# A change to a kernel

A Trainium2 kernel in raw Bass. Each change is traced through the code before it is run; then its result is given, and at the end why.

## The inputs

From the reference program:

~~~python
D_MODEL = 1024
BATCH = 1
SEQ = 1024
DEPTH = 2
GRID_W = 64
EPS = 1e-6
A_HEADS = 8
A_HEAD_DIM = D_MODEL // 16
A_WIDTH = A_HEADS * A_HEAD_DIM
CONV_WIDTH = 3
B_GROUPS = 4
B_GROUP_DIM = D_MODEL // 8
B_WIDTH = B_GROUPS * B_GROUP_DIM
EVEN_IN = 4 * A_WIDTH + 2 * B_WIDTH
EVEN_MIX = A_WIDTH + B_WIDTH
HEAD_DIM = 128
N_HEADS = D_MODEL // HEAD_DIM
N_KV_HEADS = N_HEADS // 4
Q_WIDTH = N_HEADS * HEAD_DIM
KV_WIDTH = N_KV_HEADS * HEAD_DIM
ODD_IN = 2 * Q_WIDTH + 2 * KV_WIDTH
ROPE_THETA = 10000.0
Q_BLOCK = 128
N_EVEN = (DEPTH + 1) // 2
N_ODD = DEPTH // 2
DEPTH_2 = 1
D_MIX = 2 * D_MODEL
D_POOL = D_MIX // 2
D_MLSTM = D_MIX - D_POOL
POOL_WINDOWS = (2, 4, 8, 16)
N_POOL_GROUPS = len(POOL_WINDOWS)
POOL_GROUP_DIM = D_POOL // N_POOL_GROUPS
N_HEADS_2 = 4
HEAD_DIM_2 = D_MLSTM // N_HEADS_2
QKV_BLOCK = 4
N_QKV_BLOCKS = D_MLSTM // QKV_BLOCK
CONV_WIDTH_2 = 5
CHUNK = 128
N_DIRS = 2
NEG_INF = -1e30
_drawn_inputs = setup_inputs
def setup_inputs(seed=0):
    out = dict(first_inputs(seed))
    for name, value in second_inputs(seed + 1).items():
        if name != "x":
            out[name + "_2"] = value
    return out
def setup_inputs(seed=0):
    import zlib
    import numpy as np
    out = dict(_drawn_inputs(seed))
    spreads = {}
    factors = {'norm_odd': 8.0, 'q_gain': 8.0, 'k_gain': 8.0, 'conv_b_2': 4.996}
    for name, (base, spread) in spreads.items():
        noise = np.random.default_rng([zlib.crc32(name.encode()), seed]).standard_normal(out[name].shape)
        drawn = base * np.exp(spread * noise) if base else spread * noise
        out[name] = __import__('jax').numpy.asarray(drawn.astype(out[name].dtype))
    for name, factor in factors.items():
        out[name] = (out[name] * factor).astype(out[name].dtype)
    return out
~~~

## The kernel

This version passes the check below. Parts that the changes do not touch are left out, as marked.

~~~python
from contextlib import ExitStack
import numpy as np
import concourse.bass as bass
from concourse import mybir
P = 128
S = 1024
D = 1024
KT = D // P
HALF = 512
EPS = 1e-6
F32 = mybir.dt.float32
F32R = mybir.dt.float32r
# ... lines 13 to 17 left out
HEADS, KV_HEADS = 8, 2
GROUP = HEADS // KV_HEADS
QT = S // P
# ... lines 21 to 46 left out
    def link(instruction, semaphore=None):
        semaphore = step if semaphore is None else semaphore
        instruction.then_inc(semaphore, 1)
        count[id(semaphore)] = count.get(id(semaphore), 0) + 1
        eng.wait_ge(semaphore, count[id(semaphore)])
# ... lines 52 to 55 left out
def build(nc, x_t, weight_units, channel_params, ident_in, dft_d, dft_s, rope, edge, block_mask,
          qkv_blocks, gate_w, gate_b, pool_w, reset_mask, out):
    ctx = ExitStack()
    with ctx:
        def sem(name):
            return ctx.enter_context(nc.semaphore(name))
# ... lines 62 to 73 left out
        at = [-(-nc.sbuf_base // 32) * 32]
        def keep(name, shape, dt=F32):
            tensor = nc.alloc_sbuf_tensor_at(name, shape, dt, offset=at[0])
            size = 4
            for n in shape[1:]:
                size *= n
            at[0] += -(-size // 32) * 32
            assert at[0] <= nc.sbuf_usable_end, name
            return tensor
# ... lines 83 to 95 left out
        op_start = at[0]
        op_hi = keep("op_hi", [P, KT, S], F32R)
        op_lo = keep("op_lo", [P, KT, S], F32R)
        phase_start = at[0]
        opb_hi = keep("opb_hi", [P, KT, S], F32R)
        opb_lo = keep("opb_lo", [P, KT, S], F32R)
        opb_raw = nc.alloc_sbuf_tensor_at("opb_raw", [P, KT, S], F32, offset=phase_start + 4 * S * KT)
        rest_start = at[0]
        xa = keep("xa", [P, KT, S])
        sq_a = keep("sq_a", [P, 2, S])
        acc_a = keep("acc_a", [P, S])
        rstd_start = nc.sbuf_usable_end // 32 * 32 - 4 * S
        assert at[0] <= rstd_start
        rstd_a = nc.alloc_sbuf_tensor_at("rstd_a", [P, S], F32, offset=rstd_start)
        at[0] = phase_start
        y_a = keep("y_a", [P, 2, S])
        tab_d = keep("tab_d", [P, 2, 2 * P])
        tab_s = keep("tab_s", [P, 2, RADIX, P])
        spec = keep("spec", [P, RADIX, 2 * P])
        parts = keep("parts", [P, RADIX, P])
        fold = keep("fold", [P, RADIX, P])
        bu = keep("bu", [P, RADIX, P])
        ax_sb = keep("ax_sb", [P, S])
        cv = ax_sb
        u_pad = keep("u_pad", [P, S + 2])
        sz_b = keep("sz_b", [P, S])
        stage_y = keep("stage_y", [P, 3, S])
        assert at[0] <= rest_start
# ... lines 124 to 131 stand in the diff
        rope_sb = keep("rope_sb", [P, 2, S])
        sz_q = keep("sz_q", [P, 2, S])
        y_b = keep("y_b", [P, 2, S])
        assert at[0] <= phase_start
# ... lines 136 to 143 stand in the diff
        stat_b = keep("stat_b", [P, 2, 4])
        assert at[0] <= rstd_start
        at[0] = rest_start
        xc = keep("xc", [P, KT, S])
        sq_c = keep("sq_c", [P, 2, S])
        acc_c = keep("acc_c", [P, S])
        acc_g = keep("acc_g", [P, S])
        gw_eff = keep("gw_eff", [P, 2 * KT, 16])
        edge_sb = keep("edge_sb", [P, 4, 2, PAD])
        gb_sb = keep("gb_sb", [16, 1])
        rstd_c, rstd_g = acc_c, acc_g
        at[0] = op_start + 4 * S * (2 * KT - 4)
        bdt = keep("bdt", [P, 3 * KT, P])
        gw_sb = keep("gw_sb", [P, 3 * KT, 16])
        blocks_d = keep("blocks_d", [P, 3, KT, 4])
        bmask_d = keep("bmask_d", [P, 32])
        assert at[0] <= phase_start
        at[0] = phase_start
        u_rows = keep("u_rows", [P, KT, S + 4])
        c_rows = keep("c_rows", [P, KT, S])
        conv_acc = keep("conv_acc", [P, 2, S + 2 * PAD])
        pool_pad = keep("pool_pad", [P, S + 2 * PAD])
        pooled = keep("pooled", [P, 2, S])
        sz_p = keep("sz_p", [P, S])
        y_d_start = at[0]
        y_d = keep("y_d", [P, 2, S])
        pw_sb = keep("pw_sb", [P, 2, 2, MD])
        gate_rows = keep("gate_rows", [16, S])
        at[0] = op_start
# ... lines 173 to 177 left out
        assert at[0] <= op_start + 4 * S * (2 * KT - 2)
        at[0] = op_start + 4 * S * (2 * KT - 2)
        mz_sb = keep("mz_sb", [P, 2, S])
        assert at[0] <= phase_start
        h_tok = [nc.alloc_sbuf_tensor_at(f"h_tok{h}", [P, CH, MD], F32, offset=phase_start + 8 * h * S)
                 for h in range(MH)]
        at[0] = phase_start + 4 * KT * (2 * S + 4)
# ... lines 185 to 195 left out
        rows_start = at[0]
        i_row = keep("i_row", [36, S])
        f_row = keep("f_row", [36, S])
        assert at[0] <= y_d_start
        at[0] = phase_start + 4 * KT * (2 * S + 4)
        b_row = keep("b_row", [36, S])
        a_row = keep("a_row", [36, S])
        at[0] = y_d_start + 4 * 2 * S
# ... lines 204 to 209 left out
        at[0] = rows_start
        g_rows = keep("g_rows", [32, S])
        at[0] = rows_start
        v_tok = keep("v_tok", [P, 2, CH, VE])
        at[0] += 4 * NDIR * MD
        assert at[0] >= max(phase_start + 4 * S * 3 * KT, y_d_start + 4 * 2 * S)
        bm_b = keep("bm_b", [P, NDIR, S])
        out_e = keep("out_e", [P, 2, S])
        at[0] = op_start
        o_hi = keep("o_hi", [P, 2 * KT, S], F32R)
        assert at[0] == phase_start
        xf = keep("xf", [P, KT, S])
        out_last = nc.alloc_sbuf_tensor_at("out_last", [P, 2, S], F32, offset=at[0] + 4 * S * (2 * KT - 2))
# ... lines 223 to 226 left out
        pair = [ctx.enter_context(nc.psum_tensor(f"pair{i}", [P, S], F32)) for i in range(2)]
# ... lines 228 to 255 left out
        q_scaled, z_scaled = sem("q_scaled"), sem("z_scaled")
        raw_ready = sem("raw_ready")
        qhi_ready, q_ready = sem("qhi_ready"), sem("q_ready")
# ... lines 259 to 261 left out
        p_ready, t_done, pt_hi_ready, pt_ready = sem("p_ready"), sem("t_done"), sem("pt_hi_ready"), sem("pt_ready")
        pv_done, yq_done = sem("pv_done"), sem("yq_done")
# ... lines 264 to 280 left out
        kw_ready, upd_done, state_ready, acp_ready, h_done = (
            sem("kw_ready"), sem("upd_done"), sem("state_ready"), sem("acp_ready"), sem("h_done"))
        ht_read = sem("ht_read")
        bn_ready, rh_ready, ln_done, ht_done = sem("bn_ready"), sem("rh_ready"), sem("ln_done"), sem("ht_done")
        bd_made, m_done, num_done, shift_ready, skip_ready = (
            sem("bd_made"), sem("m_done"), sem("num_done"), sem("shift_ready"), sem("skip_ready"))
        mz_in = [sem(f"mz_in{i}") for i in range(2)]
        out_made, out_stored = sem("out_made"), [sem(f"out_stored{i}") for i in range(2)]
        def last_unit(job):
            return job if job < BASE[5] else BASE[5] + Y3_UNITS.index((job - BASE[5], 1))
        def wait_job(eng, job):
            eng.wait_ge(unit_done, last_unit(job) + 1)
        OP0 = {"even": 0, "y1": KT, "odd": 2 * KT, "y2": 3 * KT, "in": 4 * KT, "y3": 5 * KT}
        UNIT0 = {"even": BASE[0], "y1": BASE[1], "odd": BASE[2], "y2": BASE[3], "in": BASE[4], "y3": BASE[5]}
        Y0 = {"y1": 0, "y2": KT, "y3": 2 * KT}
        Y_DRAM = {"y1": y1_dram, "y2": y2_dram, "y3": y3_dram}
        THROUGH = {"y1": KT - 2, "y2": KT - 1, "y3": 2 * KT - 2}
        STORED = {"y1": (0, 0), "y2": (3, 3), "y3": (7, 6)}
        def stored(layer, n):
            return 16 * (STORED[layer][n % 2] + n // 2 + 1)
        def back(layer, k):
            before = {"y1": 0, "y2": int(k < THROUGH["y1"]),
                      "y3": int(k % KT < THROUGH["y1"]) + int(k % KT < THROUGH["y2"])}[layer]
            return 16 * (before + k // KT + 1)
        def out_buffer(h):
            return out_e if h < LAST else out_last
        def side_bank(h, n):
            if h >= 1:
# ... lines 309 to 314 stand in the diff
            if h >= 1 or n in (0, 2):
                return aux[:, 0:S]
            return pair[0][:, :] if n == 5 else aux[:, S:2 * S]
        SCORES_AT = 8
        DECAY_AT = {1: (0, 3), 2: (3, 6), 3: (6, 9), 4: (9, 12), 5: (12, 15), 6: (15, 16)}
        LAST = MH - 1
        STATS_AT = {0: (0, 1), 1: (2,), 2: (3,), 3: (4, 5), 4: (6, 7)}
        FACTOR_AT = [7] * LAST + [2]
        LN_AT = [{8: (0, 1, 2), 9: (3, 4, 5), 10: (6, 7)}] * LAST + [{4: (0, 1, 2), 5: (3, 4, 5), 6: (6, 7)}]
        SKIP_AT = [(10, 11)] * LAST + [(6, 7)]
        TURN_AT = [(11, 13)] * LAST + [(7, 9)]
        SHIFT_AT = [8] * LAST + [3]
        GAIN_AT = [(12, 14)] * LAST + [(8, 10)]
        EARLY_HI = {0: 0, 1: 1, 8: 2, 9: 3, 13: 4, 14: 5}
        ROWS_AT = 2
        block = ctx.enter_context(nc.Block())
        @block.sync
        def _(sp):
            loaded = [0]
            def weights_to(n):
                for u in range(loaded[0], min(n, UNITS)):
                    if u >= 3:
                        sp.wait_ge(w_split, u - 2)
                    if u == 0:
                        sp.dma_start(w_raw[:, 0, 0:HALF], weight_units[0][:, 0:HALF]).then_inc(w_first, 16)
                        sp.dma_start(xa[:, 0, :], x_t[0]).then_inc(x_loaded[0], 16)
                        sp.dma_start(w_raw[:, 0, HALF:S], weight_units[0][:, HALF:S]).then_inc(w_loaded[0], 16)
                        continue
# ... lines 343 to 356 left out
                sp.dma_start(xa[:, k, :], x_t[k]).then_inc(x_loaded[k], 16)
                if k == 1:
                    weights_to(2)
            weights_to(3)
            sp.dma_start(ident[:, :], ident_in).then_inc(consts, 16)
            sp.dma_start(tab_d[:, :, :], dft_d).then_inc(tables_in, 16)
            sp.dma_start(tab_s[:, :, :, :], dft_s).then_inc(tables_in, 16)
            for j in range(AB):
                weights_to(6 * j + 9)
                store_y("y1", 2 * j, y_a)
                store_y("y1", 2 * j + 1, y_a)
                if j == 2:
                    sp.wait_ge(rstd_ready, 1)
                    for k in range(THROUGH["y1"]):
                        sp.wait_ge(y_stored[k % 2], stored("y1", k))
                        sp.dma_start(y1_in[k], y1_dram[k]).then_inc(y_in[k], 16)
            weights_to(BASE[2] + 3)
            for k in range(KT):
                sp.wait_ge(x_done, k + 1)
                sp.dma_start(x1_dram[k], xa[:, k, :]).then_inc(x_stored, 16)
            sp.wait_ge(unit_done, BASE[2])
            sp.dma_start(rope_sb[:, :, :], rope).then_inc(rope_in, 16)
            for h in range(HEADS):
                weights_to(min(BASE[2] + 11 + 2 * h, BASE[3] + 3))
                store_y("y2", h, y_b)
                if h == HEADS - 2:
                    sp.wait_ge(unit_done, BASE[3])
                    for k in range(THROUGH["y2"]):
                        load_y("y2", k, opb_raw, KT)
                    sp.wait_ge(s_done, QT * HEADS)
                    for k in range(KT):
                        sp.dma_start(xc[:, k, :], x1_dram[k]).then_inc(x_loaded[k], 16)
            weights_to(BASE[3] + 4)
            sp.wait_ge(op_ready, OP0["y2"] + KT)
            sp.dma_start(blocks_d[:, :, :, :], qkv_blocks[1]).then_inc(consts_d, 16)
            sp.dma_start(bmask_d[:, :], block_mask).then_inc(consts_d, 16)
            sp.dma_start(gw_sb[:, :, :], gate_w).then_inc(consts_d, 16)
            sp.dma_start(gb_sb[:, :], gate_b).then_inc(consts_d, 16)
            sp.dma_start(edge_sb[:, :, :, :], edge).then_inc(consts_d, 16)
            for k in range(KT):
                weights_to(BASE[3] + 5 + k)
                sp.wait_ge(x_done, KT + k + 1)
                sp.dma_start(x2_dram[k], xc[:, k, :]).then_inc(x_stored, 16)
            sp.wait_ge(rstd_ready, 4)
            sp.dma_start(r_dram, rstd_c[:, :]).then_inc(r_stored, 16)
            for g in range(2):
                sp.dma_start(pw_sb[:, g, :, :], pool_w[g]).then_inc(pw_loaded[g], 16)
            for g in range(4):
                weights_to(BASE[4] + 15 + 4 * g)
                store_y("y3", 2 * g, y_d)
                store_y("y3", 2 * g + 1, y_d)
                if g + 2 < 4:
                    sp.dma_start(pw_sb[:, g % 2, :, :], pool_w[g + 2]).then_inc(pw_loaded[g % 2], 16)
                if g == 2:
                    sp.wait_ge(gate_ready, 1)
                    sp.dma_start(gate_dram[:, :], gate_rows[:, :]).then_inc(gate_stored, 16)
            def load_bm(h):
                if h >= 1:
                    sp.wait_ge(wt_made, NDIR * h)
                for d in range(NDIR):
                    sp.dma_start(bm_b[:, d, :], bm_dram[MH * d + h:MH * d + h + 1, :]
# ... lines 418 to 430 left out
            for t in range(KT):
# ... lines 432 to 434 left out
                if t == ROWS_AT:
# ... lines 436 to 441 left out
                    for d in range(NDIR):
                        for n, row in enumerate((a_row, t_row, f_row, b_row)):
# ... lines 444 to 491 left out
            for k in range(KT):
                if k < 6:
                    sp.wait_ge(op_ready, OP0["y3"] + KT + k + 1)
                elif k == 6:
# ... lines 496 to 546 left out
        def _(pe):
            def unit(u, job, hi, lo, layer, kt0=0, wait_operand=False, first=True, last=True, slots=None):
# ... lines 549 to 551 left out
                acc = pair[job % 2]
# ... lines 553 to 557 left out
            def unit_tile(u, job, hi, lo, k, kt0=0, first=True, last=True, slots=None):
                acc = pair[job % 2]
# ... lines 560 to 562 left out
                for n, (w, x, kx) in enumerate(((wh, hi, khi), (wh, lo, kt0 + k), (wl, hi, khi))):
# ... lines 564 to 569 left out
            def high_products(u, k, hi, slot, acc=None, first=True):
                acc = pair[u % 2] if acc is None else acc
# ... lines 572 to 576 left out
            def low_products(u, k, lo, last, acc=None, kt0=0):
                acc = pair[u % 2] if acc is None else acc
# ... lines 579 to 613 left out
            def half_products(u, job, half, hi, lo, kt0, first, last, between=None):
                cols = slice(half * HALF, (half + 1) * HALF)
                for k in range(KT):
# ... lines 617 to 619 left out
                    for n, (w, x) in enumerate(((wh, hi[:, slot, cols]), (wh, lo[:, kt0 + k, cols]),
                                                (wl, hi[:, slot, cols]))):
                        mm = pe.matmul(pair[job % 2][:, cols], w, x, start=(first and k == 0 and n == 0),
# ... lines 623 to 693 left out
            for e in range(2, KT):
                unit(BASE[1] + e, BASE[1] + e, op_hi, op_lo, "y1")
            def v_transpose(g):
                pe.wait_ge(vt_ready, g + 1)
                if g >= 1:
                    pe.wait_ge(v_ready, g)
                for t in range(QT):
                    mm = pe.transpose(aux[:, 2 * HALF + t * P:2 * HALF + (t + 1) * P],
                                      prob[:, g, t * P:(t + 1) * P], ident[:, :])
                mm.then_inc(vtr_done, 1)
            for g in range(KV_HEADS):
                unit(BASE[2] + 2 * g, BASE[2] + 2 * g, opb_hi, opb_lo, "odd", wait_operand=(g == 0))
                if g == 0:
                    norm_stats(1, acc_a, aux[:, 0:S])
                unit(BASE[2] + 2 * g + 1, BASE[2] + 2 * g + 1, opb_hi, opb_lo, "odd")
                pe.wait_ge(qsq, g + 1)
                if g == 0:
                    pe.wait_ge(rstd_ready, 2)
                else:
                    pe.wait_ge(qrstd, g)
                for half in range(2):
                    cols = slice(half * HALF, (half + 1) * HALF)
                    mm = pe.matmul(aux[:, cols], ones[:, :], sq_b[:, cols], start=True, stop=True)
                mm.then_inc(qstat, 1)
                v_transpose(g)
            def piece(h, which, c, quarters):
                u = BASE[2] + 4 + 2 * h + which
                cols = slice(c * HALF, (c + 1) * HALF)
# ... lines 722 to 728 stand in the diff
                    wl = w_lo[:, u % 2, k * P:(k + 1) * P]
                    for n, (w, x) in enumerate(((wh, opb_hi), (wh, opb_lo), (wl, opb_hi))):
                        mm = pe.matmul(bank, w, x[:, k, cols], start=(k == 0 and n == 0),
                                       stop=(k == KT - 1 and n == 2))
                if quarters[-1] == 3:
                    mm.then_inc(bg_done if c == 0 else unit_done, 1)
            def q_stats(h, c):
                pe.wait_ge(qsq, KV_HEADS + 2 * h + c + 1)
                if h >= 1:
                    pe.wait_ge(bg_free, 6 * h + 2 + c)
                else:
                    pe.wait_ge(qrstd, KV_HEADS)
                pe.matmul(side_bank(h, 2 + c), ones[:, :], sq_b[:, c * HALF:(c + 1) * HALF],
                          start=True, stop=True).then_inc(qstat, 1)
# ... lines 743 to 749 stand in the diff
                b = (t % 2) * S
# ... lines 751 to 756 stand in the diff
                                       a[:, h % 2, rows], k[:, g, cols],
                                       start=(n == 0), stop=(n == 2))
                mm.then_inc(s_done, 1)
            def turn(t):
                pe.wait_ge(p_ready, t + 1)
                if t >= 1:
                    pe.wait_ge(pt_ready, t)
                else:
                    pe.wait_ge(bg_free, 6)
                for k in range(QT):
                    mm = pe.transpose(pair[0][:, k * P:(k + 1) * P],
                                      prob[:, t % 2, k * P:(k + 1) * P], ident[:, :])
                mm.then_inc(t_done, 1)
            def weigh_values(m):
                pe.wait_ge(pt_ready, 2 * m + 2)
# ... lines 772 to 779 stand in the diff
            pe.wait_ge(pair_free[0], (BASE[2] + 4) // 2)
            pe.wait_ge(pair_free[1], (BASE[2] + 4) // 2)
            for c in range(2):
                piece(0, 0, c, (0, 1, 2, 3))
            piece(0, 1, 0, (0, 1))
            q_stats(0, 0)
            q_stats(0, 1)
            piece(0, 1, 0, (2, 3))
# ... lines 788 to 793 stand in the diff
                    if i < 2:
# ... lines 795 to 801 stand in the diff
                    piece(h + 1, 0, 1, (1, 2, 3))
                if i == 3:
                    q_stats(h + 1, 0)
                if i >= 4 and h + 1 == HEADS - 1:
                    piece(h + 1, 1, 0, (i - 4,))
                elif i >= 4:
                    piece(h + 1, 1, (i - 4) // 2, (3,) if i % 2 else (0, 1, 2))
            for t in range(QT * HEADS):
                h, i = t // QT, t % QT
# ... lines 811 to 819 stand in the diff
                        pe.wait_ge(exp_done, QT * HEADS - 1)
# ... lines 821 to 828 stand in the diff
            first_pair(BASE[3], "y2", opb_hi, opb_lo, free=values_read, begun=5, acc=aux[:, 0:S])
            for e in range(2, KT):
                unit(BASE[3] + e, BASE[3] + e, opb_hi, opb_lo, "y2")
                if e == 3:
                    pe.wait_ge(bdt_ready, 3 * KT)
                    pe.wait_ge(x_done, KT + 1)
                    for i in range(3 * KT):
                        t, which = i // 3, i % 3
                        pos = (t if which < 2 else KT + t) * 16
                        mm = pe.matmul(aux[:, pos:pos + 16], bdt[:, i, :], gw_sb[:, which * KT + t, :],
                                       start=(which != 1), stop=(which != 0))
                    mm.then_inc(weff_done, 1)
            pe.wait_ge(weff_ready, 1)
            def gates(t):
                for half in range(2):
                    cols = slice(half * HALF, (half + 1) * HALF)
                    o = aux[0:16, 2 * HALF + half * HALF:2 * HALF + (half + 1) * HALF]
                    if t == 0:
                        pe.wait_ge(rstd_ready, 4)
                    pe.wait_ge(u_ready, t + 1)
                    pe.matmul(o, gw_eff[:, KT + t, :], u_rows[:, t, 2 + half * HALF:2 + (half + 1) * HALF],
                              start=(t == 0), stop=False)
                    pe.wait_ge(c_ready, t + 1)
                    mm = pe.matmul(o, gw_eff[:, t, :], c_rows[:, t, cols], start=False, stop=(t == KT - 1))
                if t == KT - 1:
                    mm.then_inc(gate_done, 1)
            for t in range(KT):
                unit(BASE[4] + t, BASE[4] + t, op_hi, op_lo, "in", wait_operand=(t == 0))
# ... lines 857 to 942 left out
            def inside(h, m):
# ... lines 944 to 952 left out
                pe.matmul(pair[0][:, d * HALF:d * HALF + VE], kw_t[:, h % 2, d, c * P:(c + 1) * P],
                          v_tok[:, h % 2, c, :], start=True, stop=True).then_inc(a_done, 1)
            inside(0, 0)
            for h in range(MH):
                for m in range(NDIR * CH):
# ... lines 958 to 960 left out
                    if n >= 1:
# ... lines 962 to 964 left out
                        for i in range(2):
                            mm = pe.matmul(pair[1][:, d * HALF:d * HALF + VE],
# ... lines 967 to 971 left out
                    elif h + 1 < MH:
# ... lines 973 to 1005 left out
            for n, (e, i) in enumerate(Y3_UNITS):
                if n == 2:
                    pe.wait_ge(w_split, BASE[5] + n + 1)
                    for k in range(KT):
                        pe.wait_ge(hi_ready, OP0["y3"] + KT + k + 1)
                        high_products(BASE[5] + n, k, o_hi, HI_SLOT[KT + k], pair[BASE[5] % 2], first=False)
                    for k in range(KT):
                        pe.wait_ge(op_ready, OP0["y3"] + KT + k + 1)
                        mm = low_products(BASE[5] + n, k, o_lo, True, pair[BASE[5] % 2], kt0=KT)
                    mm.then_inc(unit_done, 1)
                elif 3 <= n < 2 * KT - 2:
# ... lines 1017 to 1020 left out
        def _(act):
# ... lines 1022 to 1056 left out
            for j in range(AB):
# ... lines 1058 to 1061 left out
                link(act.activation(bu[:, :, :].rearrange("p a b -> p (a b)"), pair[u % 2][:, :],
# ... lines 1063 to 1067 left out
                link(act.activation(ax_sb[:, :], pair[(u + 1) % 2][:, :], ACT.Copy), ax_ready)
# ... lines 1069 to 1099 left out
            def raw_square(c, cols):
                act.wait_ge(q_scaled, c + 1)
# ... lines 1102 to 1111 left out
            def split_hi(r, dst, cols):
                act.wait_ge(qr_ready, r + 1)
                link(act.activation(dst, q_raw[:, 0, cols], ACT.Copy), qhi_ready)
            whole = slice(0, S)
            for g in range(KV_HEADS):
# ... lines 1117 to 1120 left out
                head_rstd()
                split_hi(g, k_hi[:, g, :], whole)
                act.wait_ge(vtr_done, g + 1)
                link(act.activation(v_hi[:, g, :, :].rearrange("p a b -> p (a b)"),
                                     aux[:, 2 * HALF:4 * HALF], ACT.Copy), vhi_ready)
            def columns(c):
                return slice(c * HALF, (c + 1) * HALF)
            def q_square_half(h, c):
                raw_square(KV_HEADS + 2 * h + c, columns(c))
            def q_swap_half(h, c):
                raw_swap(columns(c))
            def q_sums(h, c):
                act.wait_ge(qstat, KV_HEADS + 2 * h + c + 1)
                link(act.activation(rstd_b[:, columns(c)], side_bank(h, 2 + c), ACT.Copy))
                signal(bg_free)
            def q_hi_head(h):
                if h >= 2:
                    act.wait_ge(s_done, QT * (h - 1))
                split_hi(KV_HEADS + h, q_hi[:, h % 2, :], whole)
            def gate_silu(h):
                act.wait_ge(z_scaled, 2 * h + 2)
                link(act.activation(sz_q[:, h % 2, :], sz_q[:, h % 2, :], ACT.Silu), szq_ready)
            def exponentials(t):
                act.wait_ge(neg_ready, t + 1)
                if t >= 2:
                    act.wait_ge(t_done, t - 1)
                link(act.activation(prob[:, t % 2, :], aux[:, (t % 2) * S:(t % 2 + 1) * S], ACT.Exp,
                                     bias=stat_b[:, t % 2, 0:1], scale=SCORE_SCALE,
# ... lines 1149 to 1157 stand in the diff
                q_square_half(0, c)
                q_swap_half(0, c)
            for c in range(2):
                q_sums(0, c)
            head_ln(rstd_b[:, :], whole)
            head_rstd()
            q_hi_head(0)
            exponentials(0)
            for t in range(QT * HEADS):
                h, i = t // QT, t % QT
                beside = h + 1 < HEADS
                if beside and i == 4:
                    q_sums(h + 1, 1)
                turned(t)
                if t + 1 < QT * HEADS:
                    exponentials(t + 1)
                if beside and i == 1:
                    q_square_half(h + 1, 0)
                    q_swap_half(h + 1, 0)
                if i == (1 if beside else 2):
                    gate_silu(h)
                if beside and i == 3:
                    q_square_half(h + 1, 1)
                    q_sums(h + 1, 0)
# ... lines 1182 to 1189 stand in the diff
            for k in range(QT - 3, KT - 1):
                y_hi("y2", k, opb_raw[:, k, :], opb_hi)
            y_hi("y2", KT - 1, y_b[:, (KT - 1) % 2, :], opb_hi)
            for k in range(KT):
                act.wait_ge(x_done, KT + k + 1)
                link(act.activation(op_hi[:, k, :], xc[:, k, :], ACT.Copy, scale=gain_both[:, k:k + 1]), hi_ready)
                square(2, k, xc, sq_c, acc_c)
            norm_ahead(eps2_col)
            act.wait_ge(stat_done, 3)
            link(act.activation(rstd_g[:, :], aux[:, S:2 * S], ACT.Ln, bias=eps2_col[:, :], scale=1.0 / D))
            act.wait_ge(stat_done, 4)
            link(act.activation(rstd_c[:, :], aux[:, 0:S], ACT.Ln, bias=eps_col[:, :], scale=1.0 / D))
            link(act.activation(rstd_g[:, :], rstd_g[:, :], ACT.Exp, scale=-0.5), rstd_ready)
            link(act.activation(rstd_c[:, :], rstd_c[:, :], ACT.Exp, scale=-0.5), rstd_ready)
            act.wait_ge(x_stored, 32 * KT)
            def conv_silu(t):
                act.wait_ge(conv_done, t + 1)
                link(act.activation(c_rows[:, t, :], conv_acc[:, t % 2, 0:S], ACT.Silu), c_ready)
            for t in range(KT):
                conv_silu(t)
            act.wait_ge(gate_done, 1)
            act.wait_ge(consts_d, 80)
            act.wait_ge(r_stored, 16)
            link(act.activation(gate_rows[:, :], aux[0:16, 2 * HALF:4 * HALF], ACT.Identity,
                                 bias=gb_sb[:, :]), gate_ready)
            for n in range(KT):
                act.wait_ge(zp_scaled, n + 1)
                link(act.activation(sz_p[:, :], sz_p[:, :], ACT.Silu), szp_ready)
# ... lines 1218 to 1238 left out
            def take(h, n):
# ... lines 1240 to 1248 left out
                elif n < 4:
# ... lines 1250 to 1306 left out
            def inside_copy(h, m):
# ... lines 1308 to 1312 left out
                link(act.activation(num_a[:, n % 2, d, :], pair[0][:, d * HALF:d * HALF + VE],
# ... lines 1314 to 1365 left out
        def _(dve):
            link, signal = linker(dve, dve_step)
            def low_part(lo, full, hi, done):
                link(dve.tensor_tensor(lo, full, hi, ALU.subtract), done)
# ... lines 1370 to 1373 left out
            def low(k, full, op0, hi=None, lo=None):
                dve.wait_ge(hi_ready, op0 + k + 1)
                low_part((op_lo if lo is None else lo)[:, k, :], full,
# ... lines 1377 to 1408 left out
            for j in range(AB):
# ... lines 1410 to 1432 left out
                link(dve.tensor_tensor(u_pad[:, 1:S + 1], pair[u % 2][:, :], ax_sb[:, :], ALU.mult), prod_done)
# ... lines 1434 to 1443 left out
                by_token(sz_b[:, :], pair[u % 2][:, :])
# ... lines 1445 to 1456 left out
                link(dve.tensor_tensor(cv[:, :], pair[u % 2][:, :], cv[:, :], ALU.mult))
# ... lines 1458 to 1462 left out
                by_token(y_a[:, 1, :], pair[u % 2][:, :])
# ... lines 1464 to 1469 left out
            def add_residual(unit0, k, x):
                job = unit0 + k
                wait_job(dve, job)
                src = aux[:, 0:S] if job == BASE[3] else pair[job % 2][:, :]
# ... lines 1474 to 1489 left out
            def scale_head(n):
                dve.wait_ge(qrstd, n + 1)
                link(dve.tensor_tensor(q_raw[:, 0, :], q_raw[:, 0, :], rstd_b[:, :], ALU.mult), qr_ready)
            def split_lo(r, lo, hi, cols):
                dve.wait_ge(qhi_ready, r + 1)
                low_part(lo, q_raw[:, 0, cols], hi, q_ready)
            whole = slice(0, S)
            for g in range(KV_HEADS):
                u = BASE[2] + 2 * g
                wait_job(dve, u)
                by_token(q_raw[:, 0, :], pair[u % 2][:, :])
                signal(q_scaled)
# ... lines 1502 to 1505 left out
                by_token(prob[:, g, :], pair[u % 2][:, :])
                signal(vt_ready)
                free(u)
                scale_head(g)
                split_lo(g, k_lo[:, g, :], k_hi[:, g, :], whole)
                dve.wait_ge(vhi_ready, g + 1)
                low_part(v_lo[:, g, :, :].rearrange("p a b -> p (a b)"), aux[:, 2 * HALF:4 * HALF],
                         v_hi[:, g, :, :].rearrange("p a b -> p (a b)"), v_ready)
            def q_rotate_half(h, c):
                rotate(KV_HEADS + 2 * h + c, "q_gain", slice(c * HALF, (c + 1) * HALF))
            def head_columns(c):
                return slice(c * HALF, (c + 1) * HALF)
            def q_token_half(h, c):
# ... lines 1519 to 1524 left out
                link(dve.tensor_tensor(q_raw[:, 0, cols], side_bank(h, c), rstd_a[:, cols], ALU.mult), q_scaled)
                signal(bg_free)
                if c == 1:
                    signal(pair_free[u % 2])
            def z_token_half(h, c):
                u = BASE[2] + 5 + 2 * h
                if c == 0:
                    dve.wait_ge(bg_done, 2 * h + 2)
                else:
                    dve.wait_ge(unit_done, u + 1)
                cols = head_columns(c)
                link(dve.tensor_tensor(sz_q[:, h % 2, cols], side_bank(h, 4 + c), rstd_a[:, cols], ALU.mult),
                     z_scaled)
                signal(bg_free)
                if c == 1:
                    signal(pair_free[u % 2])
            def q_lo_head(h):
                split_lo(KV_HEADS + h, q_lo[:, h % 2, :], q_hi[:, h % 2, :], whole)
            def maxima(t):
                dve.wait_ge(s_done, t + 1)
                if t >= 2:
                    dve.wait_ge(exp_done, t - 1)
                link(dve.reduce_max(stat_b[:, t % 2, 2:3], aux[:, (t % 2) * S:(t % 2 + 1) * S], AX.X))
                link(dve.tensor_scalar(stat_b[:, t % 2, 0:1], stat_b[:, t % 2, 2:3], -SCORE_SCALE, None,
                                ALU.mult), neg_ready)
            def normalise(t):
                dve.wait_ge(exp_done, t + 1)
                link(dve.reciprocal(stat_b[:, t % 2, 3:4], stat_b[:, t % 2, 1:2]))
                link(dve.tensor_scalar(prob[:, t % 2, :], prob[:, t % 2, :], stat_b[:, t % 2, 3:4], None,
                                ALU.mult), p_ready)
# ... lines 1555 to 1562 stand in the diff
                if m == 0:
                    dve.wait_ge(szq_ready, h + 1)
                    if h >= 2:
                        dve.wait_ge(y_stored[h % 2], stored("y2", h - 2))
                cols = slice(m * 2 * P, (m + 1) * 2 * P)
                link(dve.tensor_tensor(y_b[:, h % 2, cols], pair[1][:, HALF:HALF + 2 * P],
                                sz_q[:, h % 2, cols], ALU.mult), yq_done)
                if m == 3:
                    signal(y_made)
            for c in range(2):
                q_token_half(0, c)
            for c in range(2):
                q_rotate_half(0, c)
            scale_head(KV_HEADS)
            q_lo_head(0)
            for c in range(2):
                z_token_half(0, c)
            maxima(0)
            maxima(1)
            normalise(0)
            for t in range(QT * HEADS):
                h, i = t // QT, t % QT
# ... lines 1585 to 1605 stand in the diff
                    q_rotate_half(h + 1, i - 3)
            gate_values(4 * HEADS - 1)
            for k in range(KT - 1):
                low(k, opb_raw[:, k, :], OP0["y2"], opb_hi, opb_lo)
            low(KT - 1, y_b[:, (KT - 1) % 2, :], OP0["y2"], opb_hi, opb_lo)
            def block_diagonal(dst, blocks, mask, done=None):
                link(dve.tensor_tensor(dst.rearrange("p (m o) -> p m o", o=4),
                                       blocks.unsqueeze(1).broadcast_to([P, 32, 4]),
                                       mask[:, :].unsqueeze(2).broadcast_to([P, 32, 4]), ALU.mult), done)
            for k in range(KT):
                dve.wait_ge(x_loaded[k], 32)
                add_residual(BASE[3], k, xc)
                gained_low(k, xc, gain_both[:, k:k + 1], OP0["in"], op_hi, op_lo)
                accumulate(2, k, sq_c, acc_c, acc_g)
                if k < 2:
                    dve.wait_ge(consts_d, 80)
                    for i in range(12 * k, 12 * k + 12):
                        block_diagonal(bdt[:, i, :], blocks_d[:, i % 3, i // 3, :], bmask_d, bdt_ready)
                if k == 3:
                    dve.wait_ge(weff_done, 1)
                    link(dve.tensor_copy(gw_eff[:, :, :].rearrange("p a b -> p (a b)"),
                                         aux[:, 0:2 * KT * 16]), weff_ready)
            def token_scaled(u, dst, done=None):
                wait_job(dve, u)
                link(dve.tensor_tensor(dst, pair[u % 2][:, :], rstd_g[:, :], ALU.mult), done)
                free(u)
            for t in range(KT):
                link(dve.memset(u_rows[:, t, 0:2], 0.0))
# ... lines 1634 to 1652 left out
            for g, w in enumerate(WINDOWS):
# ... lines 1654 to 1757 left out
            def add_parts(h, m):
# ... lines 1759 to 1774 left out
                if n >= 1:
                    dve.wait_ge(b_done, ks - 1)
                    link(dve.scalar_tensor_tensor(out=num, in0=pair[1][:, d * HALF:d * HALF + VE],
# ... lines 1778 to 1819 left out
            def y_low(k):
                src = xf[:, k % KT, :] if k < 6 or KT <= k < THROUGH["y3"] else (bm_b if k < KT else out_last)[:, k % 2, :]
                dve.wait_ge(hi_ready, OP0["y3"] + k + 1)
                low_part(o_lo[:, k, :], src, o_hi[:, HI_SLOT[k], :], op_ready)
# ... lines 1824 to 1831 left out
            for h in range(MH):
                for n in range(CH):
# ... lines 1834 to 1836 left out
                    elif h >= 1:
# ... lines 1838 to 1887 left out
            def last_sum(half):
                cols = slice(half * HALF, (half + 1) * HALF)
                dve.wait_ge(half_done, half + 1)
                link(dve.tensor_tensor(xf[:, KT - 1, cols], pair[(BASE[5] + KT - 1) % 2][:, cols],
# ... lines 1892 to 1906 left out
def _tables():
# ... lines 1908 to 1925 left out
    for g, w in enumerate(WINDOWS):
# ... lines 1927 to 1942 left out
        cols, k0 = b if isinstance(b, tuple) else (b, 0)
# ... lines 1944 to 1946 left out
def kernel(**inputs):
# ... lines 1948 to 1959 left out
    for g in range(KV_HEADS):
        units += _units(w, [cols(HEADS + g)[pair_order], cols(HEADS + KV_HEADS + g)])
    for h in range(HEADS):
        units += _units(w, [cols(h)[pair_order], cols(HEADS + 2 * KV_HEADS + h)])
# ... lines 1964 to 2000 left out
~~~

## The check

Each version is built for the chip and then run in the instruction-level simulator with its race detector on. The run must end, and the outputs must be finite and agree with the reference within bounds. A version can fail by a data race, a semaphore race, a deadlock, NaN or inf, wrong values, a read of memory that it has not written, or a refusal by the build. The simulator fills memory that was never written with NaN and refuses most reads of bytes that still belong to an earlier tile. The race detector takes semaphore waits and drains, with what follows from them, as order. Queue order serves between TensorE's matmuls and transposes, except in the row-tile case below; on another engine it does not order a compute instruction's write after an earlier compute instruction's read, whatever the distance. It also counts as data races, when nothing orders them, two engines on one PSUM bank and 32-partition quadrant, reads included; two matmuls from different row tiles of one tiling mode into one bank and quadrant; and two Pool instructions in which different Q7 cores both read or both write the same 16 partitions, the cores being counted from each operand's start partition. A wait on an engine's compute instruction covers its earlier compute instructions. Most reads of SBUF or PSUM bytes last written under another tensor's name are refused, padding included.

## Change 1, to the kernel above

~~~diff
--- before.py
+++ after.py
@@ -124,8 +124,9 @@
         y1_in = [stage_y[:, 0, :], stage_y[:, 1, :], stage_y[:, 2, :],
                  sq_a[:, 0, :], sq_a[:, 1, :], acc_a[:, :], y_a[:, 0, :], y_a[:, 1, :]]
         at[0] = op_start
-        v_hi = keep("v_hi", [P, KV_HEADS, QT, P], F32R)
-        v_lo = keep("v_lo", [P, KV_HEADS, QT, P], F32R)
+        pt_b_lo = nc.alloc_sbuf_tensor_at("pt_b_lo", [P, QT, 2 * P], F32R, offset=at[0])
+        v_all = keep("v_all", [P, KV_HEADS, 2, QT, P], F32R)
+        v_hi, v_lo = v_all[:, :, 0, :, :], v_all[:, :, 1, :, :]
         pt_hi = keep("pt_hi", [P, QT, 2 * P], F32R)
         pt_lo = keep("pt_lo", [P, QT, 2 * P], F32R)
         prob = keep("prob", [P, 2, S])
@@ -136,8 +137,9 @@
         at[0] = rest_start
         q_hi = keep("q_hi", [P, 2, S], F32R)
         q_lo = keep("q_lo", [P, 2, S], F32R)
-        k_hi = keep("k_hi", [P, KV_HEADS, S], F32R)
-        k_lo = keep("k_lo", [P, KV_HEADS, S], F32R)
+        pt_b_hi = nc.alloc_sbuf_tensor_at("pt_b_hi", [P, QT, 2 * P], F32R, offset=at[0])
+        k_all = keep("k_all", [P, KV_HEADS, 2, S], F32R)
+        k_hi, k_lo = k_all[:, :, 0, :], k_all[:, :, 1, :]
         q_raw = keep("q_raw", [P, 2, S])
         sq_b = keep("sq_b", [P, S])
         rstd_b = sq_b
@@ -309,6 +311,9 @@
                 return pair[1][:, 0:HALF]
             return (pair[1][:, 0:HALF], pair[1][:, HALF:S], aux[:, 0:HALF], aux[:, HALF:S],
                     pair[0][:, 0:HALF], pair[0][:, HALF:S])[n]
+        DEFERRED = 4 * GROUP
+        def weights_of(m):
+            return (pt_b_hi, pt_b_lo) if m >= DEFERRED and m % 2 == 0 else (pt_hi, pt_lo)
         PREP = 6
         FIRST_PREP = (0, 1, 2, 4, 5, 3)
         def prep_bank(h, n):
@@ -722,7 +727,9 @@
                 bank = side_bank(h, 4 * which + c)
                 if quarters[0] == 0:
                     pe.wait_ge(w_split, u + 1)
-                    if h >= 1:
+                    if h == 1 and which == 0 and c == 0:
+                        pe.wait_ge(q_scaled, KV_HEADS + 1)
+                    elif h >= 1:
                         pe.wait_ge(bg_free, 6 * h + 4 * which + c)
                 for k in range(2 * quarters[0], 2 * quarters[-1] + 2):
                     wh = w_hi[:, u % 2, k * P:(k + 1) * P]
@@ -743,7 +750,7 @@
             def scores(t):
                 h, i = t // QT, t % QT
                 if i == 0:
-                    pe.wait_ge(q_ready, KV_HEADS + h + 1)
+                    pe.wait_ge(qhi_ready, KV_HEADS + h + 1)
                     pe.wait_ge(v_ready, KV_HEADS)
                 if t >= 2:
                     pe.wait_ge(exp_done, t - 1)
@@ -751,6 +758,8 @@
                 g = h // GROUP
                 rows = slice(i * P, (i + 1) * P)
                 for n, (a, k) in enumerate(((q_hi, k_hi), (q_hi, k_lo), (q_lo, k_hi))):
+                    if i == 0 and n == 2:
+                        pe.wait_ge(q_ready, KV_HEADS + h + 1)
                     for half in range(2):
                         cols = slice(half * HALF, (half + 1) * HALF)
                         mm = pe.matmul(aux[:, b + half * HALF:b + (half + 1) * HALF],
@@ -772,8 +781,9 @@
                 if m >= 1:
                     pe.wait_ge(yq_done, m)
                 g = m // 4 // GROUP
+                p_hi, p_lo = weights_of(m)
                 for k in range(QT):
-                    for n, (v, p) in enumerate(((v_hi, pt_hi), (v_hi, pt_lo), (v_lo, pt_hi))):
+                    for n, (v, p) in enumerate(((v_hi, p_hi), (v_hi, p_lo), (v_lo, p_hi))):
                         mm = pe.matmul(pair[1][:, HALF:HALF + 2 * P], v[:, g, k, :], p[:, k, :],
                                        start=(k == 0 and n == 0), stop=(k == QT - 1 and n == 2))
                 mm.then_inc(pv_done, 1)
@@ -788,6 +798,7 @@
             piece(0, 1, 1, (0, 1, 2, 3))
             scores(0)
             scores(1)
+            piece(1, 0, 0, (0, 1))
             def beside(t):
                 h, i = t // QT, t % QT
                 if h == HEADS - 1:
@@ -795,7 +806,7 @@
                         piece(h, 1, 1, (2 * i, 2 * i + 1))
                     return
                 if i == 0:
-                    piece(h + 1, 0, 0, (0, 1, 2, 3))
+                    piece(h + 1, 0, 0, (0, 1, 2, 3) if h >= 1 else (2, 3))
                 if i == 1:
                     piece(h + 1, 0, 1, (0,))
                 if i == 2:
@@ -811,9 +822,14 @@
                 if i == 4 and h + 1 < HEADS:
                     q_stats(h + 1, 1)
                 turn(t)
+                if i % 2 == 0 and t // 2 - 1 >= DEFERRED:
+                    weigh_values(t // 2 - 1)
+                if i == 6:
+                    beside(t)
                 if t + 2 < QT * HEADS:
                     scores(t + 2)
-                beside(t)
+                if i != 6:
+                    beside(t)
                 if h == HEADS - 1 and i >= QT - 2:
                     if i == QT - 2:
                         pe.wait_ge(w_split, BASE[3] + 1)
@@ -821,8 +837,9 @@
                     for k in ((0, 1, 2) if i == QT - 2 else (3, 4)):
                         pe.wait_ge(hi_ready, OP0["y2"] + k + 1)
                         high_products(BASE[3], k, opb_hi, k, aux[:, 0:S])
-                if i % 2:
+                if i % 2 and t // 2 < DEFERRED:
                     weigh_values(t // 2)
+            weigh_values(4 * HEADS - 1)
             def values_read():
                 pe.wait_ge(yq_done, 4 * HEADS)
             pe.wait_ge(pt_ready, QT * HEADS)
@@ -1149,9 +1166,10 @@
                                      accum_out=stat_b[:, t % 2, 1:2]), exp_done)
             def turned(t):
                 act.wait_ge(t_done, t + 1)
-                if t >= 2:
-                    act.wait_ge(pv_done, t // 2)
-                link(act.activation(pt_hi[:, :, (t % 2) * P:(t % 2 + 1) * P],
+                m = t // 2
+                if m >= 1:
+                    act.wait_ge(pv_done, m if m <= DEFERRED else m - 1)
+                link(act.activation(weights_of(m)[0][:, :, (t % 2) * P:(t % 2 + 1) * P],
                                      pair[0][:, :].rearrange("p (k q) -> p k q", k=QT),
                                      ACT.Copy), pt_hi_ready)
             for c in range(2):
@@ -1182,8 +1200,8 @@
                     q_swap_half(h + 1, 1)
                 if beside and i == 4:
                     head_ln(rstd_b[:, :], whole)
+                if beside and i == 5:
                     head_rstd()
-                if beside and i == 5:
                     q_hi_head(h + 1)
                 if not beside and i >= 3:
                     y_hi("y2", i - 3, opb_raw[:, i - 3, :], opb_hi)
@@ -1555,8 +1573,9 @@
             def turned_low(t):
                 dve.wait_ge(pt_hi_ready, t + 1)
                 cols = slice((t % 2) * P, (t % 2 + 1) * P)
-                low_part(pt_lo[:, :, cols], pair[0][:, :].rearrange("p (k q) -> p k q", k=QT),
-                         pt_hi[:, :, cols], pt_ready)
+                p_hi, p_lo = weights_of(t // 2)
+                low_part(p_lo[:, :, cols], pair[0][:, :].rearrange("p (k q) -> p k q", k=QT),
+                         p_hi[:, :, cols], pt_ready)
             def gate_values(n):
                 h, m = n // 4, n % 4
                 dve.wait_ge(pv_done, n + 1)
@@ -1585,21 +1604,21 @@
                 beside = h + 1 < HEADS
                 if beside and i in (1, 3):
                     q_token_half(h + 1, i // 2)
-                if beside and h + 1 < HEADS - 1 and i == 6:
-                    z_token_half(h + 1, 0)
                 if beside and h >= 1 and i == 0:
                     z_token_half(h, 1)
                 if not beside and i in (0, 2):
                     z_token_half(h, i // 2)
-                if beside and i == 5:
-                    scale_head(KV_HEADS + h + 1)
                 turned_low(t)
+                if beside and h + 1 < HEADS - 1 and i == 5:
+                    z_token_half(h + 1, 0)
                 if t + 1 < QT * HEADS:
                     normalise(t + 1)
                 if beside and i == 5:
-                    q_lo_head(h + 1)
+                    scale_head(KV_HEADS + h + 1)
                 if t + 2 < QT * HEADS:
                     maxima(t + 2)
+                if beside and i == 5:
+                    q_lo_head(h + 1)
                 if t >= 2 and t % 2 == 0:
                     gate_values(t // 2 - 1)
                 if beside and i in (3, 4):
~~~

### Trace

1. Hunks in order.
   - Allocation: v_hi and v_lo become views of `v_all`; `pt_b_lo` is laid over `op_start`.
   - k_hi and k_lo become views of `k_all`; `pt_b_hi` is laid where `k_all` begins.
   - `DEFERRED` = 16 and `weights_of(m)` select pt_b for even m >= 16.
   - `piece` for h == 1, which 0, c 0 waits on q_scaled instead of bg_free.
   - `scores` first waits on qhi_ready, and on q_ready only before the third product.
   - `weigh_values` reads `weights_of(m)`.
   - Half of piece(1, 0, 0) moves ahead of the loop.
   - In the PE loop, weigh_values(m) for m >= 16 runs at t = 2m+2, with one call after the loop; `beside` precedes `scores` at i == 6.
   - ACT `turned` gets new pv_done waits and destination; head_rstd moves to i == 5.
   - DVE `turned_low` gets new buffers; z_token_half, scale_head and q_lo_head move.

2. Sizes. `pt_b_lo` is 8*256*4 = 8192 bytes. `v_all` holds 2*2*8*128*4 = 16384 bytes, and its group 0 (hi then lo) is the first 8192. `pt_b_hi` starts after q_hi and q_lo, at rest_start + 16384, and takes 8192 bytes: exactly `k_all` group 0. Totals do not grow, and the dtype stays F32R.

3. Is group 0 dead when pt_b is first written? The first m is 16, so t = 32. ACT `turned(32)` waits `t_done` 33. On PE, scores(31), the last reader of k group 0, was issued at t = 29, before turn(32). Matmuls complete in program order, so that wait covers it. For v group 0, weigh_values(15) runs at t = 31 (15 < 16), and `turned(32)` waits pv_done 16. DVE writes `pt_b_lo` after pt_hi_ready 33, which inherits both. This end of the lifetime is ordered.

4. Are the alternating buffers reused safely? m = 17 writes pt_hi after pv_done 16, so weigh(15) is done. m = 18 writes pt_b_hi after pv_done 17, so weigh(16) is done. The last even one, m = 30, writes at t = 60 and 61 after pv_done 29, which covers weigh(28). The `m - 1` wait closes this.

5. Can the deferral deadlock? At t = 34 PE issues turn(34), needing p_ready 35 (normalise(34), DVE t = 33) and pt_ready 34. Then weigh(16) needs yq_done 16, which is gate_values(15) in DVE t = 32. DVE gate_values(16) at t = 34 needs pv_done 17, which PE gives after turn(34). ACT turned(36) needs pv_done 17, already issued. At the end weigh(31) needs yq_done 31 (gate_values(30), DVE t = 62), and gate_values(31) follows the DVE loop. No cycle.

6. Do the moved prologue and head steps hold?
   - piece(1, 0, 0) writes pair[1][:, 0:HALF]. Its previous tenant was side_bank(0, 0), read by q_token_half(0, 0), whose link raises q_scaled to 3 after two key signals. `KV_HEADS + 1` is 3, so that read is covered.
   - z_token_half(h+1, 0) at i == 5 waits for bg_done from piece quarter 3 at PE i == 5. Ahead of it PE needs only turn(t) and scores(t+2), and the latter needs exp_done t+1, which precedes. No normalise(t+1) is needed.
   - At i == 6 `beside` goes first and needs z_token_half(h+1, 0), issued at i == 5. It closes.
   - scale_head at i == 5 waits qrstd, raised by ACT at i == 5 after exponentials(t+1), whose neg_ready came from maxima(t+1) at i == 4. q_hi_head follows scale_head, and q_lo_head follows qhi_ready. In `scores`, q_lo is read only after the q_ready wait.

7. What next uses the bytes under `pt_b_hi`? `at[0] = rest_start` then `xc = keep("xc", [P, KT, S])`: row k starts at rest_start + 4096k. Rows 4 and 5 cover rest_start + 16384 to + 24576, precisely `pt_b_hi`. Those rows are filled by SP at h == HEADS - 2:
   `sp.wait_ge(s_done, QT * HEADS)`
   `sp.dma_start(xc[:, k, :], x1_dram[k])`.
   The wait for 64 scores freed q_hi, q_lo and k_all, because scores was their only late reader. Does it also free `pt_b_hi`?

8. Run the tail. scores(63) is issued at PE t = 61, after turn(61), so s_done reaches 64 there.
   - m = 30 is even and >= 16, so its tile is pt_b. ACT `turned(61)` writes columns 128 to 255 of `pt_b_hi` after t_done 62. Its start is ordered after turn(61), but nothing makes SP wait for its end.
   - DVE `turned_low(61)` then reads `p_hi`.
   - PE weigh_values(30) reads all of `pt_b_hi` at t = 62, after turn(62) and after pt_ready 62. That is later in PE order than scores(63), so s_done 64 cannot cover it.

9. Could an earlier SP wait supply the order? `unit_done` BASE[3] comes from head 7's last piece, issued by t = 57. store_y("y2", 6) concerns head 6, ending with gate_values(27) at DVE t = 56. The body of load_y is left out, but it is called only for k < THROUGH["y2"] = 7, so its sources are heads 0 to 6. Head 7's y_made needs gate_values(31), and store_y for h = 7 comes after these loads in the SP loop. The x1_dram loads show no wait between them. Hence no printed wait reaches pv_done 31. The DMA writes of xc[4] and xc[5] are unordered against turned(61), turned_low(61) and weigh_values(30).

10. Does `pt_b_lo` have the same problem? Its bytes become op_hi row 0 and 1, written by ACT after `x_done` KT + k + 1. That follows the residual of a y2 unit, which PE finishes after weigh(31). It is ordered.

11. Weighing. The allocation, alternation, deferral and head reordering all close. The one open place is xc rows 4 and 5 landing on `pt_b_hi` with only s_done 64 ahead of them. It exists on every schedule, since no wait orders the pair. Depending on timing the overwrite could also give wrong weights or a read of another tensor's bytes, but the unordered access is what the detector should report first. The forecast is a data race at the end of the attention phase.

Verdict before the run: it fails with a data race (chance of passing: 4 in 100).

### Result

The version failed with a data race.

~~~text
RaceCondition: Single-core race (core 0)
WRITE(xc_95) without proper synchronization with prior op READ(pt_b_hi_90) which is DVE instruction #608, but this WRITE is only synchronized with DVE instructions through #604. The current op is SDMA packets on HWDGE queue of SP (qSPDynamicHW) engines 0,1,2,3,4,5,6,7,8,9,10,11,12,13,14,15 (#107 on engine 0).
Prior Instruction I-14008 : DVE TensorTensor wait:S[pt_hi_ready]>=62 out=[dt.float32r@pt_b_lo_80_set+128:[[2048, 128], [256, 8], [1, 128]]] in=[dt.float32@pair0_set:[[1024, 128], [1, 1024]], dt.float32r@pt_b_hi_90_set+128:[[2048, 128], [256, 8], [1, 128]]] op=AluOpType.subtract  update:S[pt_ready]++1
Current Instruction I-357 :  SP DMACopy out=[dt.float32@xc_95_set+4096:[[8192, 128], [1, 1024]]] in=[dt.float32@x1_dram_set+524288:[[1024, 128], [1, 1024]]] queue=qSPDynamicHW mode=Copy oob_is_err=True cce_op=AluOpType.bypass single_packet=False ant_dge_precooked=True  update:S[x_loaded4]+=16
~~~

## Trying a fix

Steps 7 to 9 found it: DVE #608, wait pt_hi_ready>=62, is turned_low(61) reading `pt_b_hi`; x_loaded4 marks SP's write of xc row 4, ordered only through #604. The loads of rows 4 and 5 need `pv_done` 31, from weigh_values(30).

~~~diff
--- before.py
+++ after.py
@@ -391,4 +391,6 @@
                     sp.wait_ge(s_done, QT * HEADS)
                     for k in range(KT):
+                        if k == 4:
+                            sp.wait_ge(pv_done, 4 * HEADS - 1)
                         sp.dma_start(xc[:, k, :], x1_dram[k]).then_inc(x_loaded[k], 16)
             weights_to(BASE[3] + 4)
~~~

weigh_values(30) waits for pt_ready 62, so pv_done 31 covers its own reads, turned_low(61) and ACT's last write. The new risk is a deadlock, but the weights to BASE[3] + 3 and the y2 loads are issued before this wait, and PE reaches that product at t = 62 without rows 4 to 7. Counts and space stay the same. What remains is a later fault that this race hid, in code partly left out. Chance of passing: 90 in 100.

The patched version passed the check.

The run confirms the cause: the race is gone and no second fault shows, though the patched version was not run on a chip. It is a cure with little excess. Rows 6 and 7, which needed only s_done 64, now queue on SP behind the wait for rows 4 and 5. No run tested a hunk of the change alone, so none is proven separately.

## Why change 1 failed

A wait covers only what precedes the increments that it counts. That follows from the code's semaphores. Before the change, `scores` was the last reader of these bytes, which were then all of k_hi, so `sp.wait_ge(s_done, QT * HEADS)` protected them.

A chip is exposed too: the Trainium skill's architecture overview calls unsynchronised concurrent access to one memory a real hazard. Actual corruption was not run.

The trace in hindsight. Steps 7 and 8 decided it, and both hold. The writes by turned(61) and the reads by weigh_values(30) are likely also unordered in the failing version, but the message does not name them.

Step 9 rested partly on left-out lines, the body of load_y, and step 10 on the unprinted place where x_done is raised. The message settles step 9 for DVE. The pass of the patched version agrees with steps 3 to 6 and 10: the simulator found no other fault.

To carry over. When a new buffer is laid over dead bytes and outlives their old tenant, find every later writer of those bytes, DMA refills included, and check that some wait, directly or through what it implies, orders it after the new buffer's last read and write, and not only after the old tenant's.
